# A change to a kernel

A Trainium2 kernel in Tile. Each change is traced through the code before it is run; then its result is given, and at the end why.

## The inputs

From the reference program:

~~~python
D_MODEL = 1024
BATCH = 1
SEQ = 1024
DEPTH = 1
DEC_BATCH = 8
DEC_SEQ = 1
PAST_LEN = 8192
PAGE_SIZE = 128
D_A = D_MODEL
CHUNK = 128
N_GROUPS_A = D_A // CHUNK
GD_A = D_A // N_GROUPS_A
D_B = D_MODEL
POOL_WINDOWS = (2, 4, 8, 16)
N_GROUPS_B = len(POOL_WINDOWS)
GD_B = D_B // N_GROUPS_B
POOL_BUF = max(POOL_WINDOWS) - 1
PLE_DIM = 256
EPS = 1e-6
SPLITS = (D_A, 2 * D_A, 3 * D_A, 3 * D_A + D_B, 3 * D_A + 2 * D_B, 3 * D_A + 2 * D_B + D_MODEL)
D_IN = 3 * D_A + 2 * D_B + 2 * D_MODEL
kernel_name = "gated_chunk_gmlp_pool_hybrid_step"
_drawn_inputs = setup_inputs
def setup_inputs(seed: int = 0) -> dict:
    key = jax.random.key(seed)
    ks = jax.random.split(key, 32)
    f32 = jnp.float32
    nrm = lambda k, shape, s: jax.random.normal(k, shape, f32) * s
    return {
        "x_prompt": nrm(ks[0], (BATCH, SEQ, D_MODEL), 1.0),
        "x_sample": nrm(ks[1], (DEC_BATCH, DEC_SEQ, D_MODEL), 1.0),
        "state_pool": nrm(ks[2], (DEPTH, DEC_BATCH, POOL_BUF, D_B), 1.0),
        "p_prompt": nrm(ks[3], (DEPTH, BATCH, SEQ, PLE_DIM), 1.0),
        "p_sample": nrm(ks[4], (DEPTH, DEC_BATCH, DEC_SEQ, PLE_DIM), 1.0),
        "pre_g": 1.0 + nrm(ks[5], (DEPTH, D_MODEL), 0.02),
        "w_in": nrm(ks[6], (DEPTH, D_MODEL, D_IN), D_MODEL ** -0.5),
        "ln_g": 1.0 + nrm(ks[7], (DEPTH, D_A), 0.02),
        "ln_b": nrm(ks[8], (DEPTH, D_A), 0.02),
        "w_s": nrm(ks[9], (DEPTH, N_GROUPS_A, CHUNK, CHUNK), CHUNK ** -0.5),
        "b_s": 1.0 + nrm(ks[10], (DEPTH, N_GROUPS_A, CHUNK), 0.02),
        "w_pool": nrm(ks[11], (DEPTH, N_GROUPS_B, GD_B, GD_B), GD_B ** -0.5),
        "pool_scale": 1.0 + nrm(ks[12], (DEPTH, D_B), 0.02),
        "w_pa": nrm(ks[13], (DEPTH, D_A, D_MODEL), D_A ** -0.5),
        "w_pb": nrm(ks[14], (DEPTH, D_B, D_MODEL), D_B ** -0.5),
        "w_out": nrm(ks[15], (DEPTH, D_MODEL, D_MODEL), D_MODEL ** -0.5),
        "post_g": 1.0 + nrm(ks[16], (DEPTH, D_MODEL), 0.02),
        "w_ple": nrm(ks[17], (DEPTH, PLE_DIM, D_MODEL), PLE_DIM ** -0.5),
        "w_pg": nrm(ks[18], (DEPTH, D_MODEL, D_MODEL), D_MODEL ** -0.5),
        "ple_in_g": 1.0 + nrm(ks[19], (DEPTH, D_MODEL), 0.02),
        "ple_out_g": 1.0 + nrm(ks[20], (DEPTH, D_MODEL), 0.02),
    }
def setup_inputs(seed=0):
    import zlib
    import numpy as np
    out = dict(_drawn_inputs(seed))
    spreads = {}
    factors = {'ln_g': 8.01,
     'ln_b': 8.462,
     'b_s': 33.898,
     'pool_scale': 23.579,
     'post_g': 13.128,
     'ple_in_g': 29.597,
     'ple_out_g': 19.795}
    for name, (base, spread) in spreads.items():
        noise = np.random.default_rng([zlib.crc32(name.encode()), seed]).standard_normal(out[name].shape)
        drawn = base * np.exp(spread * noise) if base else spread * noise
        out[name] = __import__('jax').numpy.asarray(drawn.astype(out[name].dtype))
    for name, factor in factors.items():
        out[name] = (out[name] * factor).astype(out[name].dtype)
    return out
~~~

## The kernel

This version passes the check below. Lines that stand in the diff are not repeated here, as marked.

~~~python
from contextlib import ExitStack
import concourse.bass as bass
import concourse.tile as tile
from concourse import mybir
from concourse._compat import with_exitstack
from concourse.masks import make_identity
F32 = mybir.dt.float32
F32R = mybir.dt.float32r
BF16 = mybir.dt.bfloat16
AF = mybir.ActivationFunctionType
ALU = mybir.AluOpType
P = 128
D = 1024
NB = D // P
SEQ = 1024
NS = 8
T = SEQ + NS
NJ = 3
JW = T // NJ
HALF = 512
EPS = 1e-6
POOL_BUF = 15
WINDOWS = (2, 4, 8, 16)
PLE = 256
SLOTS = 52
U0, V0, ZA0, XB0, ZB0, GA0, GB0 = (i * D for i in range(7))
@with_exitstack
def tile_hybrid_step(
    ctx: ExitStack,
    tc: tile.TileContext,
    x_prompt, x_sample, state_pool, p_prompt, p_sample, pre_g, w_in, ln_g, ln_b,
    w_s, b_s, w_pool, pool_scale, w_pa, w_pb, w_out, post_g, w_ple, w_pg,
    ple_in_g, ple_out_g,
    y_prompt, y_sample, o_chunk_v, o_pool, o_schunk_v, o_spool,
):
    nc = tc.nc
    cpool = ctx.enter_context(tc.tile_pool(name="consts", bufs=1))
    spool = ctx.enter_context(tc.tile_pool(name="slots", bufs=SLOTS))
    small = ctx.enter_context(tc.tile_pool(name="small", bufs=48))
    psum = ctx.enter_context(tc.tile_pool(name="psum", bufs=8, space=bass.MemoryType.PSUM))
    x_prompt, p_prompt, y_prompt = x_prompt[0], p_prompt[0, 0], y_prompt[0]
    x_sample, p_sample, y_sample = x_sample[:, 0], p_sample[0, :, 0], y_sample[:, 0]
    w_in, w_pa, w_pb, w_out, w_ple, w_pg = w_in[0], w_pa[0], w_pb[0], w_out[0], w_ple[0], w_pg[0]
    w_s, b_s, w_pool, state = w_s[0], b_s[0], w_pool[0], state_pool[0]
    n_name = [0]
    def slot(name, shape=(P, T), dt=F32):
        n_name[0] += 1
        return spool.tile(list(shape), dt, tag="slot", name=f"{name}_{n_name[0]}", bufs=SLOTS,
                          padded_shape=None)
    def sm(name):
        n_name[0] += 1
        return small.tile([P, 1], F32, tag="sm", name=f"{name}_{n_name[0]}")
    def bank(name):
        n_name[0] += 1
        return psum.tile([P, 512], F32, tag="bank", name=f"{name}_{n_name[0]}")
    f32 = lambda ap: ap.bitcast(F32)
    def split(src, hi, lo):
        nc.scalar.activation(out=hi, in_=src, func=AF.Copy)
        nc.vector.tensor_tensor(out=lo, in0=src, in1=f32(hi), op=ALU.subtract)
    def dma(out, in_):
        nc.sync.dma_start(out=out, in_=in_)
    ident = cpool.tile([P, P], F32, tag="ident", name="ident")
    make_identity(nc, ident)
    mhalf = cpool.tile([P, 1], F32, tag="mhalf", name="mhalf")
    nc.gpsimd.memset(mhalf, -0.5)
    rc = cpool.tile([P, POOL_BUF], F32, tag="rc", name="rc")
    for j in range(POOL_BUF):
        nc.gpsimd.memset(rc[:, j : j + 1], 1.0 / (j + 1))
    junk = cpool.tile([P, D], BF16, tag="junk", name="junk")
    def rstd(parts, n=P):
        t = sm("ms")
        if len(parts) == 2:
            s = sm("ss")
            nc.gpsimd.tensor_tensor(out=s[:n], in0=parts[0][:n], in1=parts[1][:n], op=ALU.add)
        else:
            s = parts[0]
        nc.gpsimd.tensor_scalar(out=t[:n], in0=s[:n], scalar1=1.0 / D, scalar2=EPS,
                                op0=ALU.mult, op1=ALU.add)
        r = sm("rstd")
        nc.gpsimd.tensor_tensor(out=r[:n], in0=t[:n], in1=mhalf[:n], op=ALU.pow)
        return r
    def square_sum(src, n=P):
        s = sm("ssq")
        nc.scalar.activation(out=junk[:n, : src.shape[1]], in_=src, func=AF.Square, accum_out=s[:n])
        return s
    class Moving:
# ... lines 87 to 101 stand in the diff
        for k in range(w.nk):
            wh, wl = w.at(n, k)
            nc.tensor.matmul(ps, hi(k), wh, start=k == 0, stop=False)
            nc.tensor.matmul(ps, hi(k), wl, start=False, stop=False)
            nc.tensor.matmul(ps, lo(k), wh, start=False, stop=k == w.nk - 1)
    def sample_matmul(st, w, n):
        ps = bank("sps")
        for k in range(w.nk):
            wh, wl = w.at(n, k)
            nc.tensor.matmul(ps, st[:, k, :], wh, start=k == 0, stop=False)
            nc.tensor.matmul(ps, st[:, k, :], wl, start=False, stop=k == w.nk - 1)
        low = slot("slow", (P, HALF))
        nc.scalar.activation(out=low[:NS, :], in_=ps[32 : 32 + NS, :], func=AF.Copy)
        full = slot("sfull", (P, HALF))
        nc.vector.tensor_tensor(out=full[:NS, :], in0=ps[:NS, :], in1=low[:NS, :], op=ALU.add)
        return full
    def transposed_split(ps, gain, hi, lo):
        if gain is None:
            nc.scalar.activation(out=hi, in_=ps, func=AF.Copy)
            nc.vector.tensor_tensor(out=lo, in0=ps, in1=f32(hi), op=ALU.subtract)
        else:
            nc.scalar.activation(out=hi, in_=ps, func=AF.Copy, scale=gain)
            nc.vector.scalar_tensor_tensor(out=lo, in0=ps, scalar=gain, in1=f32(hi),
                                           op0=ALU.mult, op1=ALU.subtract)
    def transpose_pair(srcs, hi, lo, t0, gains, nk):
        n = len(srcs) * P
        for k2 in range(0, nk, 2):
            ps = bank("pst")
            for kk in range(2):
                for i, s in enumerate(srcs):
                    o = kk * n + i * P
                    nc.tensor.transpose(ps[:, o : o + P], s[:, (k2 + kk) * P : (k2 + kk + 1) * P], ident)
            for kk in range(2):
                k = k2 + kk
                transposed_split(ps[:, kk * n : (kk + 1) * n], gains[k],
                                 hi[k][:, t0 : t0 + n], lo[k][:, t0 : t0 + n])
    def sample_stationary(src, gains, nk):
        st = slot("sst", (P, nk, P), F32R)
        nc.gpsimd.memset(f32(st), 0.0)
        for k4 in range(0, nk, 4):
            m = min(4, nk - k4)
            ps = bank("psst")
            for kk in range(m):
                nc.tensor.transpose(ps[:, kk * P : (kk + 1) * P],
                                    src[:, (k4 + kk) * P : (k4 + kk + 1) * P], ident)
            for kk in range(m):
# ... lines 148 to 207 stand in the diff
        nm = sm("nmean")
        nc.gpsimd.tensor_scalar(out=nm[:n], in0=s[:n], scalar1=-1.0 / D, scalar2=None, op0=ALU.mult)
        ssq = sm("vssq")
        nc.scalar.activation(out=junk[:n], in_=v[:n], func=AF.Square, bias=nm[:n], accum_out=ssq[:n])
        r = rstd([ssq], n)
        nc.vector.tensor_scalar(out=v[:n], in0=v[:n], scalar1=nm[:n], scalar2=r[:n],
# ... lines 214 to 249 stand in the diff
        for n in range(2):
            full = sample_matmul(xst, wv, n)
            s = sm("svs")
            nc.scalar.activation(out=v[:NS, n * HALF : (n + 1) * HALF], in_=full[:NS, :],
                                 func=AF.Gelu_apprx_tanh, accum_out=s[:NS])
# ... lines 255 to 260 stand in the diff
                             start=True, stop=True)
# ... lines 262 to 295 stand in the diff
            self.src, self.nk, self.rhs, self.done = src, nk, rhs, done
    def start_load(u):
        u.raw = slot("wraw", (P, u.nk, P))
        dma(u.raw, u.src.rearrange("(k p) m -> p k m", p=P))
    def start_split(u):
        u.hi = slot("whi", (P, u.nk, P), F32R)
        u.lo = slot("wlo", (P, u.nk, P), F32R)
        split(u.raw, u.hi, u.lo)
    def products(u):
        hi, lo = u.rhs()
        ps = [bank("acc") for _ in range(NJ)]
        for k in range(u.nk):
            for i, (w, x) in enumerate(((u.hi, hi), (u.hi, lo), (u.lo, hi))):
                for j in range(NJ):
                    nc.tensor.matmul(ps[j][:, :JW], w[:, k, :], x[k][:, j * JW : (j + 1) * JW],
                                     start=k == 0 and i == 0, stop=k == u.nk - 1 and i == 2)
        return [p[:, :JW] for p in ps]
    def js(t, j):
        return t[:, j * JW : (j + 1) * JW]
    def activated(ps, func, name):
        t = slot(name)
        for j in range(NJ):
            nc.scalar.activation(out=js(t, j), in_=ps[j], func=func)
        return t
    def mul(out, a, b):
        nc.vector.tensor_tensor(out=out, in0=a, in1=b, op=ALU.mult)
    def split_tile(src, name):
        hi, lo = slot(name + "h", dt=F32R), slot(name + "l", dt=F32R)
        split(src, hi, lo)
        return hi, lo
    x_rhs = lambda: (xh, xl)
    inp = lambda c0, b: w_in[:, c0 + b * P : c0 + (b + 1) * P]
    gates = {}
    ya_h, ya_l = [None] * NB, [None] * NB
    yb_h, yb_l = [None] * NB, [None] * NB
    m1 = [None] * NB
    def do_u(b):
        def done(ps):
            gates["u", b] = activated(ps, AF.Gelu_apprx_tanh, "u")
        return Unit(inp(U0, b), NB, x_rhs, done)
    def do_za(b):
        def done(ps):
            z = activated(ps, AF.Silu, "za")
            g = gates.pop(("u", b))
            mul(g, g, z)
            mul(g, g, smix[b])
            ya_h[b], ya_l[b] = split_tile(g, "ya")
        return Unit(inp(ZA0, b), NB, x_rhs, done)
    def do_gate(c0, b, key):
        def done(ps):
            gates[key, b] = activated(ps, AF.Sigmoid, key)
        return Unit(inp(c0, b), NB, x_rhs, done)
    def do_pa(b):
        def done(ps):
            m1[b] = gates.pop(("ga", b))
            for j in range(NJ):
                mul(js(m1[b], j), ps[j], js(m1[b], j))
# ... lines 353 to 358 stand in the diff
            levels = w.bit_length() - 1
            if b == 0:
                st = slot("state", (P, D))
                dma(st[: NS * POOL_BUF], state.rearrange("b r d -> (b r) d"))
                state_sb["s"] = st
                state_sb["tail"] = slot("tail", (P, D))
            if b % 2 == 0:
                m = small.tile([P, NS], F32, tag="mask", name=f"mask{b}", bufs=2)
                nc.gpsimd.memset(m, 1.0)
                nc.gpsimd.affine_select(out=m, in_=m, pattern=[[-POOL_BUF, NS]], compare_op=ALU.is_ge,
                                        fill=0.0, base=w - 1 - POOL_BUF, channel_multiplier=1)
                nc.gpsimd.affine_select(out=m, in_=m, pattern=[[POOL_BUF, NS]], compare_op=ALU.is_ge,
                                        fill=0.0, base=POOL_BUF - 1, channel_multiplier=-1)
                state_sb["m"] = m
            x = activated(ps, AF.Copy, "xb")
            n = NS * POOL_BUF
# ... lines 375 to 383 stand in the diff
            for lev in range(levels):
                d = 1 << lev
                o = free.pop(0)
                nc.vector.tensor_tensor(out=o[:, d:SEQ], in0=s[:, d:SEQ], in1=s[:, : SEQ - d], op=ALU.add)
                nc.gpsimd.tensor_copy(out=o[:, :d], in_=s[:, :d])
                if s is not x:
                    free.append(s)
                s = o
            nc.vector.tensor_tensor(out=s[:, SEQ:T], in0=sp[:, :NS], in1=x[:, SEQ:T], op=ALU.add)
            fix = small.tile([P, POOL_BUF], F32, tag="fix", name=f"fix{b}", bufs=2)
            nc.vector.tensor_tensor(out=fix[:, : w - 1], in0=s[:, : w - 1], in1=rc[:, : w - 1], op=ALU.mult)
            nc.vector.scalar_tensor_tensor(out=s, in0=s, scalar=1.0 / w, in1=x,
                                           op0=ALU.mult, op1=ALU.subtract)
# ... lines 397 to 406 stand in the diff
            gates["zb", b] = activated(ps, AF.Silu, "zb")
        return Unit(inp(ZB0, b), NB, x_rhs, done)
    def do_mix(b):
        g, half = divmod(b, 2)
# ... lines 411 to 430 stand in the diff
    for b in range(NB):
# ... lines 432 to 568 stand in the diff
_OUTS = [((1, 1024, 1024), 'float32'), ((8, 1, 1024), 'float32'), ((1, 1, 128, 1024), 'float32'),
         ((1, 1, 15, 1024), 'float32'), ((1, 8, 1, 1024), 'float32'), ((1, 8, 15, 1024), 'float32')]
def kernel(**inputs):
    import numpy as _np
    import concourse.bacc as _bacc
    import concourse.tile as _tile
    from concourse import mybir as _mybir
    from concourse.bass_utils import run_bass_kernel_spmd as _run
    nc = _bacc.Bacc("TRN2", target_bir_lowering=False, num_devices=1, dynamic_dma_scratch_size=1024)
    arrays, args = {}, []
    for name in _INS:
        a = _np.ascontiguousarray(inputs[name])
        arrays[f"in_{name}_dram"] = a
        args.append(nc.dram_tensor(f"in_{name}_dram", a.shape, _mybir.dt.from_np(a.dtype), kind="ExternalInput").ap())
# ... lines 583 to 589 stand in the diff
~~~

## The check

Each version is built for the chip and then run in the instruction-level simulator with its race detector on. The run must end, and the outputs must be finite and agree with the reference within bounds. A version can fail by a data race, a semaphore race, a deadlock, NaN or inf, wrong values, a read of memory that it has not written, or a refusal by the build. The simulator fills memory that was never written with NaN and refuses most reads of bytes that still belong to an earlier tile. Tile gives a tile its slot at its first write; tiles of one tag take their slots in the order in which the code first writes them, while other ready work may be reordered; a deadlock over slots is found when the kernel is built.

## Change 1, to the kernel above

~~~diff
--- before.py
+++ after.py
@@ -87,15 +87,20 @@
         def __init__(self, src, nk, name):
             self.src, self.nk, self.name = src, nk, name
             self.raw, self.hi, self.lo = {}, {}, {}
-        def load(self, n):
+        def fetch(self, n):
             for kk in range(self.nk // 2):
-                r = slot(f"{self.name}raw", (P, 2, HALF))
+                r = self.raw[n, kk] = slot(f"{self.name}raw", (P, 2, HALF))
                 dma(r, self.src[kk * 2 * P : (kk + 1) * 2 * P, n * HALF : (n + 1) * HALF]
                     .rearrange("(k p) m -> p k m", p=P))
+        def cut(self, n):
+            for kk in range(self.nk // 2):
                 hi = slot(f"{self.name}hi", (P, 2, HALF), F32R)
                 lo = slot(f"{self.name}lo", (P, 2, HALF), F32R)
-                split(r, hi, lo)
+                split(self.raw.pop((n, kk)), hi, lo)
                 self.hi[n, kk], self.lo[n, kk] = hi, lo
+        def drop(self, n):
+            for kk in range(self.nk // 2):
+                del self.hi[n, kk], self.lo[n, kk]
         def at(self, n, k):
             return self.hi[n, k // 2][:, k % 2, :], self.lo[n, k // 2][:, k % 2, :]
     def token_matmul(ps, hi, lo, w, n):
@@ -148,60 +153,57 @@
                 transposed_split(ps[:, kk * P : kk * P + NS], gains[k4 + kk],
                                  st[:, k4 + kk, :NS], st[:, k4 + kk, 32 : 32 + NS])
         return st
-    def normed(src_dram, n=P):
+    def loaded(src_dram, n=P):
         xt = slot("x", (P, D))
         if n < P:
             nc.gpsimd.memset(xt, 0.0)
         dma(xt[:n], src_dram)
+        return xt
+    def norm(xt, n=P):
         r = rstd([square_sum(xt[:n], n)], n)
         nc.vector.tensor_scalar_mul(xt[:n], xt[:n], r[:n])
-        return xt
+    def x_pair(pair):
+        return [loaded(x_prompt[t * P : (t + 1) * P, :]) for t in (2 * pair, 2 * pair + 1)]
+    xts = {0: x_pair(0)}
     vecs = cpool.tile([P, P], F32, tag="vecs", name="vecs")
     nc.gpsimd.memset(vecs, 0.0)
-    for i, v in enumerate((pre_g, ple_in_g, pool_scale)):
+    for i, v in enumerate((pre_g, pool_scale)):
         dma(vecs[i * NB : (i + 1) * NB, :], v[0].rearrange("(k p) -> k p", p=P))
-    first = [normed(x_prompt[t * P : (t + 1) * P, :]) for t in range(2)]
     wv = Moving(w_in[:, V0 : V0 + D], NB, "wv")
+    wv.fetch(0)
+    xts[1] = x_pair(1)
+    for xt in xts[0]:
+        norm(xt)
     vps = bank("vecs")
     nc.tensor.transpose(vps[:, :P], vecs, ident)
-    gvec = cpool.tile([P, 3 * NB], F32, tag="gvec", name="gvec")
-    nc.vector.tensor_copy(gvec, vps[:, : 3 * NB])
+    gvec = cpool.tile([P, 2 * NB], F32, tag="gvec", name="gvec")
+    nc.vector.tensor_copy(gvec, vps[:, : 2 * NB])
     col = lambda i, k: gvec[:, i * NB + k : i * NB + k + 1]
     pre_cols = [col(0, k) for k in range(NB)]
-    ple_cols = [col(1, k) for k in range(NB)]
     xh = [slot("xh", dt=F32R) for _ in range(NB)]
     xl = [slot("xl", dt=F32R) for _ in range(NB)]
-    transpose_pair(first, xh, xl, 0, pre_cols, NB)
-    wv.load(0)
-    wv.load(1)
-    def spatial_weights():
-        ws = slot("ws", (P, NB, P))
-        dma(ws, w_s.rearrange("h t s -> t h s"))
-        w00 = cpool.tile([P, NB], F32, tag="w00", name="w00")
-        dma(w00, w_s[:, 0, 0].partition_broadcast(P))
+    def x_transposed(pair):
+        transpose_pair(xts.pop(pair), xh, xl, 2 * pair * P, pre_cols, NB)
+    def row_broadcast(src, name):
+        t = slot(name, (P, D))
+        dma(t, src.partition_broadcast(P))
+        return t
+    def spatial_weights(ws, w00):
         diag = cpool.tile([P, NB, NS], F32, tag="diag", name="diag")
         for h in range(NB):
             nc.gpsimd.tensor_scalar(out=diag[:, h, :], in0=ident[:, :NS], scalar1=w00[:, h : h + 1],
                                     scalar2=None, op0=ALU.mult)
         nc.gpsimd.affine_select(out=ws, in_=ws, pattern=[[0, NB], [-1, P]], compare_op=ALU.is_ge,
                                 fill=0.0, base=0, channel_multiplier=1)
-        wh = slot("wsh", (P, NB, P), F32R)
-        wl = slot("wsl", (P, NB, P), F32R)
+        tiles = []
         for h4 in range(0, NB, 4):
+            w = slot("wst", (P, 4, 2, P), F32R)
             ps = bank("psw")
             for i in range(4):
                 nc.tensor.transpose(ps[:, i * P : (i + 1) * P], ws[:, h4 + i, :], ident)
-            split(ps.rearrange("p (h t) -> p h t", t=P), wh[:, h4 : h4 + 4, :], wl[:, h4 : h4 + 4, :])
-        return wh, wl, diag
-    def row_broadcast(src, name):
-        t = slot(name, (P, D))
-        dma(t, src.partition_broadcast(P))
-        return t
-    lng = row_broadcast(ln_g[0], "lng")
-    lnb = row_broadcast(ln_b[0], "lnb")
-    bsb = row_broadcast(b_s.rearrange("h t -> (h t)"), "bsb")
-    smix = None
-    wsh = wsl = diag = None
+            split(ps.rearrange("p (h t) -> p h t", t=P), w[:, :, 0, :], w[:, :, 1, :])
+            tiles.append(w)
+        return tiles, diag
     def layernorm(v, sums, n=P):
         s = sm("vsum")
         nc.gpsimd.tensor_tensor(out=s[:n], in0=sums[0][:n], in1=sums[1][:n], op=ALU.add)
@@ -214,36 +216,40 @@
                                 op0=ALU.add, op1=ALU.mult)
         nc.vector.tensor_tensor(out=v[:n], in0=v[:n], in1=lng[:n], op=ALU.mult)
         nc.vector.tensor_tensor(out=v[:n], in0=v[:n], in1=lnb[:n], op=ALU.add)
-    def v_half(t, n, v, sums):
+    vt, vsums, vhi = {}, {}, {}
+    def v_half(t, n):
+        if n == 0:
+            vt[t], vsums[t] = slot("v", (P, D), F32R), []
         ps = bank("v")
         cols = slice(t * P, (t + 1) * P)
         token_matmul(ps, lambda k: xh[k][:, cols], lambda k: xl[k][:, cols], wv, n)
         s = sm("vs")
-        nc.scalar.activation(out=v[:, n * HALF : (n + 1) * HALF], in_=ps, func=AF.Gelu_apprx_tanh,
-                             accum_out=s)
-        sums.append(s)
-    def v_finish(t, v, sums):
-        layernorm(v, sums)
+        nc.scalar.activation(out=f32(vt[t])[:, n * HALF : (n + 1) * HALF], in_=ps,
+                             func=AF.Gelu_apprx_tanh, accum_out=s)
+        vsums[t].append(s)
+    def v_finish(t):
+        v = f32(vt[t])
+        layernorm(v, vsums[t])
         if t == NB - 1:
             dma(o_chunk_v[0, 0], v)
-        hi = slot("vh", (P, D), F32R)
-        lo = slot("vl", (P, D), F32R)
-        split(v, hi, lo)
-        return hi, lo
-    def spatial(t, hi, lo):
-        for h4 in range(0, NB, 4):
-            ps = bank("mix")
-            for h in range(h4, h4 + 4):
-                o = ps[:, (h - h4) * P : (h - h4 + 1) * P]
-                c = slice(h * P, (h + 1) * P)
-                nc.tensor.matmul(o, hi[:, c], wsh[:, h, :], start=True, stop=False)
-                nc.tensor.matmul(o, hi[:, c], wsl[:, h, :], start=False, stop=False)
-                nc.tensor.matmul(o, lo[:, c], wsh[:, h, :], start=False, stop=True)
-            for h in range(h4, h4 + 4):
-                nc.vector.tensor_tensor(out=smix[h][:, t * P : (t + 1) * P],
-                                        in0=ps[:, (h - h4) * P : (h - h4 + 1) * P],
-                                        in1=bsb[:, h * P : (h + 1) * P], op=ALU.add)
-    def sample_v(xst):
+        vhi[t] = slot("vh", (P, D), F32R)
+        split(v, vhi[t], vt[t])
+    def spatial(pair):
+        for h in range(NB):
+            w = wst[h // 4][:, h % 4]
+            ps = bank("mix").rearrange("p (t c s) -> p t c s", t=2, c=2)
+            c = slice(h * P, (h + 1) * P)
+            for i in range(2):
+                t = 2 * pair + i
+                nc.tensor.matmul(ps[:, i], vhi[t][:, c], w, start=True, stop=False)
+                nc.tensor.matmul(ps[:, i, 0], vt[t][:, c], w[:, 0], start=False, stop=True)
+            o = smix[h][:, 2 * pair * P : (2 * pair + 2) * P].rearrange("p (t s) -> p t s", t=2)
+            nc.vector.tensor_tensor(out=o, in0=ps[:, :, 0], op=ALU.add,
+                                    in1=bsb[:, c].unsqueeze(1).to_broadcast([P, 2, P]))
+            nc.vector.tensor_tensor(out=o, in0=ps[:, :, 1], in1=o, op=ALU.add)
+        for t in (2 * pair, 2 * pair + 1):
+            del vt[t], vhi[t]
+    def sample_v():
         v = slot("sv", (P, D))
         nc.gpsimd.memset(v, 0.0)
         sums = []
@@ -255,6 +261,8 @@
             sums.append(s)
         layernorm(v, sums, NS)
         dma(o_schunk_v[0, :, 0], v[:NS])
+        return v
+    def sample_spatial(v):
         ps = bank("smix")
         for h in range(NB):
             nc.tensor.matmul(ps[:, h * NS : (h + 1) * NS], v[:, h * P : (h + 1) * P], diag[:, h, :],
@@ -262,34 +270,61 @@
         for h in range(NB):
             nc.vector.tensor_scalar(out=smix[h][:, SEQ:T], in0=ps[:, h * NS : (h + 1) * NS],
                                     scalar1=bsb[:, h * P : h * P + 1], scalar2=None, op0=ALU.add)
-    waiting = []
-    sample_x = normed(x_sample, NS)
-    xst = None
-    for pair in range(NB // 2):
-        toks = (2 * pair, 2 * pair + 1)
-        vs = [(slot("v", (P, D)), []) for _ in toks]
-        if pair == 0:
-            nxt = [normed(x_prompt[t * P : (t + 1) * P, :]) for t in (2, 3)]
-        for t, (v, sums) in zip(toks, vs):
-            v_half(t, 0, v, sums)
-        if pair < NB // 2 - 1:
-            transpose_pair(nxt, xh, xl, (2 * pair + 2) * P, pre_cols, NB)
-            if pair < NB // 2 - 2:
-                nxt = [normed(x_prompt[t * P : (t + 1) * P, :]) for t in (2 * pair + 4, 2 * pair + 5)]
-        if pair == 0:
-            wsh, wsl, diag = spatial_weights()
-            smix = [slot("smix") for _ in range(NB)]
-            xst = sample_stationary(sample_x, pre_cols, NB)
-            for k in range(NB):
-                nc.gpsimd.tensor_copy(out=xh[k][:, SEQ:T], in_=f32(xst[:, k, :NS]))
-                nc.gpsimd.tensor_copy(out=xl[k][:, SEQ:T], in_=f32(xst[:, k, 32 : 32 + NS]))
-        for w in waiting:
-            spatial(*w)
-        for t, (v, sums) in zip(toks, vs):
-            v_half(t, 1, v, sums)
-        if pair == 1:
-            sample_v(xst)
-        waiting = [(t, *v_finish(t, v, sums)) for t, (v, sums) in zip(toks, vs)]
+    x_transposed(0)
+    wv.cut(0)
+    wv.fetch(1)
+    for xt in xts[1]:
+        norm(xt)
+    ws = slot("ws", (P, NB, P))
+    dma(ws, w_s.rearrange("h t s -> t h s"))
+    w00 = cpool.tile([P, NB], F32, tag="w00", name="w00")
+    dma(w00, w_s[:, 0, 0].partition_broadcast(P))
+    lng = row_broadcast(ln_g[0], "lng")
+    lnb = row_broadcast(ln_b[0], "lnb")
+    bsb = row_broadcast(b_s.rearrange("h t -> (h t)"), "bsb")
+    xts[2] = x_pair(2)
+    sample_x = loaded(x_sample, NS)
+    v_half(0, 0)
+    v_half(1, 0)
+    x_transposed(1)
+    wv.cut(1)
+    v_half(2, 0)
+    v_half(3, 0)
+    wst, diag = spatial_weights(ws, w00)
+    v_half(0, 1)
+    v_half(1, 1)
+    for xt in xts[2]:
+        norm(xt)
+    for t in (0, 1):
+        v_finish(t)
+    v_half(2, 1)
+    v_half(3, 1)
+    x_transposed(2)
+    xts[3] = x_pair(3)
+    for t in (2, 3):
+        v_finish(t)
+    smix = [slot("smix") for _ in range(NB)]
+    spatial(0)
+    v_half(4, 0)
+    v_half(5, 0)
+    for xt in xts[3]:
+        norm(xt)
+    norm(sample_x, NS)
+    v_half(4, 1)
+    v_half(5, 1)
+    x_transposed(3)
+    xst = sample_stationary(sample_x, pre_cols, NB)
+    for k in range(NB):
+        nc.gpsimd.tensor_copy(out=xh[k][:, SEQ:T], in_=f32(xst[:, k, :NS]))
+        nc.gpsimd.tensor_copy(out=xl[k][:, SEQ:T], in_=f32(xst[:, k, 32 : 32 + NS]))
+    for t in (4, 5):
+        v_finish(t)
+    spatial(1)
+    sv = sample_v()
+    for t in (6, 7):
+        v_half(t, 0)
+    for t in (6, 7):
+        v_half(t, 1)
     units = []
     class Unit:
         def __init__(self, src, nk, rhs, done):
@@ -353,6 +388,15 @@
         return Unit(w_pa[:, b * P : (b + 1) * P], NB, lambda: (ya_h, ya_l), done)
     state_sb = {}
     q_h, q_l = {}, {}
+    later = []
+    def tail_of(b, x):
+        tail = state_sb["tail"]
+        ps = bank("tail")
+        nc.tensor.transpose(ps[:, :P], x[:, T - P : T], ident)
+        nc.scalar.activation(out=tail[96:P, b * P : (b + 1) * P], in_=ps[96:P, :P], func=AF.Copy)
+        if b == NB - 1:
+            dma(o_pool[0, 0], tail[P - NS - POOL_BUF : P - NS, :])
+            dma(o_spool[0, :, POOL_BUF - 1, :], tail[P - NS : P, :])
     def do_xb(b):
         def done(ps):
             w = WINDOWS[b // 2]
@@ -375,9 +419,7 @@
             sp = bank("state")
             nc.tensor.matmul(sp[:, :NS], state_sb["s"][:n, b * P : (b + 1) * P], state_sb["m"][:n, :],
                              start=True, stop=True)
-            nc.tensor.transpose(sp[:, P : 2 * P], x[:, T - P : T], ident)
-            nc.scalar.activation(out=state_sb["tail"][96:P, b * P : (b + 1) * P],
-                                 in_=sp[96:P, P : 2 * P], func=AF.Copy)
+            later.append(lambda: tail_of(b, x))
             s, free = x, [slot("win")]
             if levels > 1:
                 free.append(slot("win"))
@@ -397,10 +439,6 @@
             nc.vector.tensor_tensor(out=s[:, : w - 1], in0=fix[:, : w - 1], in1=x[:, : w - 1],
                                     op=ALU.subtract)
             q_h[b], q_l[b] = split_tile(s, "q")
-            if b == NB - 1:
-                tail = state_sb["tail"]
-                dma(o_pool[0, 0], tail[P - NS - POOL_BUF : P - NS, :])
-                dma(o_spool[0, :, POOL_BUF - 1, :], tail[P - NS : P, :])
         return Unit(inp(XB0, b), NB, x_rhs, done)
     def do_zb(b):
         def done(ps):
@@ -411,20 +449,34 @@
         def done(ps):
             z = gates.pop(("zb", b))
             for j in range(NJ):
-                nc.vector.scalar_tensor_tensor(out=js(z, j), in0=ps[j], scalar=col(2, b), in1=js(z, j),
+                nc.vector.scalar_tensor_tensor(out=js(z, j), in0=ps[j], scalar=col(1, b), in1=js(z, j),
                                                op0=ALU.mult, op1=ALU.mult)
             yb_h[b], yb_l[b] = split_tile(z, "yb")
         return Unit(w_pool[g][:, half * P : (half + 1) * P], 2,
                     lambda: ([q_h[2 * g], q_h[2 * g + 1]], [q_l[2 * g], q_l[2 * g + 1]]), done)
-    m_h, m_l = [None] * NB, [None] * NB
+    m_h, m_l = {}, {}
+    mst = {}
+    def m_split(b):
+        c, k = divmod(b, 4)
+        if not mst:
+            mst["t"] = slot("mst", (P, NB, P), F32R)
+            nc.gpsimd.memset(f32(mst["t"]), 0.0)
+        for q in range(4):
+            if k == 0 or (c, q) not in m_h:
+                m_h[c, q] = slot("mh", (P, 4, 2 * P), F32R)
+                m_l[c, q] = slot("ml", (P, 4, 2 * P), F32R)
+            split(m1[b][:, q * 2 * P : (q + 1) * 2 * P], m_h[c, q][:, k, :], m_l[c, q][:, k, :])
+        st = mst["t"]
+        split(m1[b][:, SEQ:T], st[:, b, :NS], st[:, b, 32 : 32 + NS])
+        m1[b] = None
     def do_pb(b):
         def done(ps):
             g = gates.pop(("gb", b))
             for j in range(NJ):
                 mul(js(g, j), ps[j], js(g, j))
             nc.vector.tensor_tensor(out=m1[b], in0=m1[b], in1=g, op=ALU.add)
-            if b == NB - 1:
-                m_h[b], m_l[b] = split_tile(m1[b], "m")
+            if b >= NB - 2:
+                m_split(b)
         return Unit(w_pb[:, b * P : (b + 1) * P], NB, lambda: (yb_h, yb_l), done)
     for q in range(0, NB, 2):
         units += [do_u(q), do_u(q + 1), do_za(q), do_za(q + 1)]
@@ -432,137 +484,208 @@
         units += [do_gate(GA0, b, "ga"), do_pa(b)]
     for g in range(0, NB, 2):
         units += [do_xb(g), do_xb(g + 1), do_zb(g), do_zb(g + 1), do_mix(g), do_mix(g + 1)]
-    for b in range(NB):
+    for b in range(NB - 2):
         units += [do_gate(GB0, b, "gb"), do_pb(b)]
+    for b in (NB - 2, NB - 1):
+        units.append(do_gate(GB0, b, "gb"))
+    for b in (NB - 2, NB - 1):
+        units.append(do_pb(b))
     wo = Moving(w_out, NB, "wo")
     LOAD, SPLIT = 2, 1
     for i in range(LOAD):
         start_load(units[i])
     for i in range(SPLIT):
         start_split(units[i])
+    for t in (6, 7):
+        v_finish(t)
+    spatial(2)
     for i, u in enumerate(units):
         if i + LOAD < len(units):
             start_load(units[i + LOAD])
         if i + SPLIT < len(units):
             start_split(units[i + SPLIT])
-        if i == 1:
-            for w in waiting:
-                spatial(*w)
+        if i == len(units) - 2:
+            for b in range(NB - 2):
+                m_split(b)
+            wo.fetch(0)
         if i == len(units) - 1:
-            for b in range(NB - 1):
-                m_h[b], m_l[b] = split_tile(m1[b], "m")
-            wo.load(0)
-        u.done(products(u))
+            wo.cut(0)
+        ps = products(u)
+        for f in later:
+            f()
+        later.clear()
+        u.done(ps)
         if i == 0:
             dma(o_spool[0, :, : POOL_BUF - 1, :], state[:, 1:, :])
-    postb = row_broadcast(post_g[0], "postb")
-    wo.load(1)
-    mst = slot("mst", (P, NB, P), F32R)
-    nc.gpsimd.memset(f32(mst), 0.0)
-    for k in range(NB):
-        nc.gpsimd.tensor_copy(out=mst[:, k, :NS], in_=f32(m_h[k][:, SEQ:T]))
-        nc.gpsimd.tensor_copy(out=mst[:, k, 32 : 32 + NS], in_=f32(m_l[k][:, SEQ:T]))
+            later.append(lambda: (spatial(3), sample_spatial(sv)))
     S = NB
-    groups = [(0, 1), (2, 3, S), (4, 5), (6, 7)]
     rows = lambda t: NS if t == S else P
     x_of = lambda t: x_sample if t == S else x_prompt[t * P : (t + 1) * P, :]
     y_of = lambda t: y_sample if t == S else y_prompt[t * P : (t + 1) * P, :]
-    h_of = {}
     wg = Moving(w_pg, NB, "wg")
-    for gi, group in enumerate(groups):
-        xs = {}
-        parts = {t: [] for t in group}
-        for t in group:
-            xs[t] = slot("xres", (P, D))
-            dma(xs[t][: rows(t)], x_of(t))
-            h_of[t] = slot("h", (P, D))
-        for n in range(2):
-            cols = slice(n * HALF, (n + 1) * HALF)
-            for t in group:
-                r = rows(t)
-                if t == S:
-                    ps = sample_matmul(mst, wo, n)
-                else:
-                    ps = bank("o")
-                    tok = slice(t * P, (t + 1) * P)
-                    token_matmul(ps, lambda k: m_h[k][:, tok], lambda k: m_l[k][:, tok], wo, n)
-                parts[t].append(square_sum(ps[:r, :HALF], r))
-                mul(h_of[t][:r, cols], ps[:r, :HALF], postb[:r, cols])
-            if gi == len(groups) - 1:
-                wg.load(n)
-        for t in group:
-            r = rows(t)
-            rs = rstd(parts[t], r)
-            nc.vector.scalar_tensor_tensor(out=h_of[t][:r], in0=h_of[t][:r], scalar=rs[:r],
-                                           in1=xs[t][:r], op0=ALU.mult, op1=ALU.add)
-    ph = [slot("ph", dt=F32R) for _ in range(2)]
-    pl = [slot("pl", dt=F32R) for _ in range(2)]
-    none = [None] * NB
-    for pair in range(NB // 2):
-        src = []
-        for t in (2 * pair, 2 * pair + 1):
-            pt = slot("p", (P, PLE))
-            dma(pt, p_prompt[t * P : (t + 1) * P, :])
-            src.append(pt)
-        transpose_pair(src, ph, pl, 2 * pair * P, none, 2)
-    psl = slot("psamp", (P, PLE))
-    nc.gpsimd.memset(psl, 0.0)
-    dma(psl[:NS], p_sample)
-    pst = sample_stationary(psl, none, 2)
     we = Moving(w_ple, 2, "we")
-    we.load(0)
-    we.load(1)
-    outb = row_broadcast(ple_out_g[0], "outb")
-    def gate_input(t):
+    postb = row_broadcast(post_g[0], "postb")
+    wo.fetch(1)
+    h_of, o_parts = {}, {}
+    def out_half(t, n):
+        r = rows(t)
+        cols = slice(n * HALF, (n + 1) * HALF)
+        if n == 0:
+            h_of[t], o_parts[t] = slot("h", (P, D)), []
+        if t == S:
+            ps = sample_matmul(mst["t"], wo, n)
+        else:
+            ps = bank("o")
+            tok = slice(t % 2 * P, (t % 2 + 1) * P)
+            token_matmul(ps, lambda k: m_h[k // 4, t // 2][:, k % 4, tok],
+                         lambda k: m_l[k // 4, t // 2][:, k % 4, tok], wo, n)
+        o_parts[t].append(square_sum(ps[:r, :HALF], r))
+        mul(h_of[t][:r, cols], ps[:r, :HALF], postb[:r, cols])
+    def out_finish(t):
+        r = rows(t)
+        xs = slot("xres", (P, D))
+        dma(xs[:r], x_of(t))
+        rs = rstd(o_parts[t], r)
+        nc.vector.scalar_tensor_tensor(out=h_of[t][:r], in0=h_of[t][:r], scalar=rs[:r], in1=xs[:r],
+                                       op0=ALU.mult, op1=ALU.add)
+    hn_of, ready = {}, {}
+    def gate_norm(t):
         r = rows(t)
         h = h_of[t]
         rs = rstd([square_sum(h[:r], r)], r)
-        hn = slot("hn", (P, D))
+        hn = hn_of[t] = slot("hn", (P, D))
         if t == S:
             nc.gpsimd.memset(hn, 0.0)
-        nc.vector.tensor_scalar_mul(hn[:r], h[:r], rs[:r])
+        nc.vector.scalar_tensor_tensor(out=hn[:r], in0=h[:r], scalar=rs[:r], in1=pleb[:r],
+                                       op0=ALU.mult, op1=ALU.mult)
+    def gate_input(t):
+        hn = hn_of.pop(t)
         if t == S:
-            return sample_stationary(hn, ple_cols, NB), None
+            ready[t] = sample_stationary(hn, [None] * NB, NB), None
+            return
         hi = slot("hth", (P, NB, P), F32R)
         lo = slot("htl", (P, NB, P), F32R)
         for k4 in range(0, NB, 4):
             ps = bank("pht")
-            for k in range(k4, k4 + 4):
-                nc.tensor.transpose(ps[:, (k - k4) * P : (k - k4 + 1) * P], hn[:, k * P : (k + 1) * P], ident)
-            for k in range(k4, k4 + 4):
-                transposed_split(ps[:, (k - k4) * P : (k - k4 + 1) * P], ple_cols[k], hi[:, k, :], lo[:, k, :])
-        return hi, lo
-    ready = {t: gate_input(t) for t in groups[0]}
-    for gi, group in enumerate(groups):
-        parts = {t: [] for t in group}
-        ge = {t: slot("ge", (P, D)) for t in group}
+            for k in range(4):
+                nc.tensor.transpose(ps[:, k * P : (k + 1) * P], hn[:, (k4 + k) * P : (k4 + k + 1) * P], ident)
+            split(ps.rearrange("p (k t) -> p k t", t=P), hi[:, k4 : k4 + 4], lo[:, k4 : k4 + 4])
+        ready[t] = hi, lo
+    ph, pl = [None] * 2, [None] * 2
+    def embedding_inputs():
+        praw = slot("p", (P, NB, P)), slot("p", (P, NB, P))
+        psl = slot("psamp", (P, PLE))
+        nc.gpsimd.memset(psl, 0.0)
+        for i in range(2):
+            dma(praw[i], p_prompt[:, i * P : (i + 1) * P].rearrange("(t p) c -> p t c", p=P))
+        dma(psl[:NS], p_sample)
+        we.fetch(0)
+        we.fetch(1)
+        for i in range(2):
+            ph[i], pl[i] = slot("ph", dt=F32R), slot("pl", dt=F32R)
+            for t4 in range(0, NB, 4):
+                ps = bank("pp")
+                for t in range(4):
+                    nc.tensor.transpose(ps[:, t * P : (t + 1) * P], praw[i][:, t4 + t, :], ident)
+                c = slice(t4 * P, (t4 + 4) * P)
+                split(ps, ph[i][:, c], pl[i][:, c])
+        st = sample_stationary(psl, [None] * 2, 2)
+        we.cut(0)
+        we.cut(1)
+        return st
+    ge, g_parts = {}, {}
+    def gate_half(t, n):
+        r = rows(t)
+        cols = slice(n * HALF, (n + 1) * HALF)
+        if n == 0:
+            ge[t], g_parts[t] = slot("ge", (P, D)), []
+        hi, lo = ready[t]
+        if t == S:
+            pe = sample_matmul(pst, we, n)
+            pg = sample_matmul(hi, wg, n)
+        else:
+            pg, pe = bank("pg"), bank("pe")
+            tok = slice(t * P, (t + 1) * P)
+            token_matmul(pe, lambda k: ph[k][:, tok], lambda k: pl[k][:, tok], we, n)
+            token_matmul(pg, lambda k: hi[:, k, :], lambda k: lo[:, k, :], wg, n)
+        g = ge[t][:r, cols]
+        nc.scalar.activation(out=g, in_=pg[:r, :HALF], func=AF.Sigmoid)
+        mul(g, pe[:r, :HALF], g)
+        g_parts[t].append(square_sum(g, r))
+        mul(g, g, outb[:r, cols])
+    def gate_finish(t):
+        r = rows(t)
+        rs = rstd(g_parts[t], r)
+        g = ge.pop(t)
         for n in range(2):
             cols = slice(n * HALF, (n + 1) * HALF)
-            for t in group:
-                r = rows(t)
-                hi, lo = ready[t]
-                if t == S:
-                    pg = sample_matmul(hi, wg, n)
-                    pe = sample_matmul(pst, we, n)
-                else:
-                    pg, pe = bank("pg"), bank("pe")
-                    tok = slice(t * P, (t + 1) * P)
-                    token_matmul(pg, lambda k: hi[:, k, :], lambda k: lo[:, k, :], wg, n)
-                    token_matmul(pe, lambda k: ph[k][:, tok], lambda k: pl[k][:, tok], we, n)
-                g = ge[t][:r, cols]
-                nc.scalar.activation(out=g, in_=pg[:r, :HALF], func=AF.Sigmoid)
-                mul(g, pe[:r, :HALF], g)
-                parts[t].append(square_sum(g, r))
-                mul(g, g, outb[:r, cols])
-            if n == 0 and gi + 1 < len(groups):
-                for t in groups[gi + 1]:
-                    ready[t] = gate_input(t)
-        for t in group:
-            r = rows(t)
-            rs = rstd(parts[t], r)
-            nc.vector.scalar_tensor_tensor(out=ge[t][:r], in0=ge[t][:r], scalar=rs[:r],
-                                           in1=h_of[t][:r], op0=ALU.mult, op1=ALU.add)
-            dma(y_of(t), ge[t][:r])
+            nc.vector.scalar_tensor_tensor(out=g[:r, cols], in0=g[:r, cols], scalar=rs[:r],
+                                           in1=h_of[t][:r, cols], op0=ALU.mult, op1=ALU.add)
+            dma(y_of(t)[:, cols], g[:r, cols])
+    for t in range(NB):
+        out_half(t, 0)
+        if t == 1:
+            wo.cut(1)
+    out_half(S, 0)
+    wo.drop(0)
+    wg.fetch(0)
+    pleb = row_broadcast(ple_in_g[0], "pleb")
+    for t in range(2):
+        out_half(t, 1)
+    wg.cut(0)
+    for t in range(2):
+        out_finish(t)
+    for t in range(2):
+        gate_norm(t)
+    for t in (2, 3):
+        out_half(t, 1)
+    for t in range(2):
+        gate_input(t)
+    for t in (4, 5, S):
+        out_half(t, 1)
+    for t in (2, 3):
+        out_finish(t)
+    pst = embedding_inputs()
+    outb = row_broadcast(ple_out_g[0], "outb")
+    for t in (6, 7):
+        out_half(t, 1)
+    for t in (S, 4, 5):
+        out_finish(t)
+    wg.fetch(1)
+    for t in (0, 1):
+        gate_half(t, 0)
+    wg.cut(1)
+    for t in (6, 7):
+        out_finish(t)
+    for t in (2, 3, S):
+        gate_norm(t)
+    for t in (2, 3, S):
+        gate_input(t)
+    for t in (2, 3, S):
+        gate_half(t, 0)
+    for t in (0, 1):
+        gate_half(t, 1)
+        gate_finish(t)
+    for t in (4, 5):
+        gate_norm(t)
+    for t in (4, 5):
+        gate_input(t)
+    for t in (2, 3, S):
+        gate_half(t, 1)
+        gate_finish(t)
+    for t in (6, 7):
+        gate_norm(t)
+    gate_half(4, 0)
+    for t in (6, 7):
+        gate_input(t)
+    gate_half(5, 0)
+    for t in (4, 5):
+        gate_half(t, 1)
+        gate_finish(t)
+    for t in (6, 7):
+        for n in range(2):
+            gate_half(t, n)
+        gate_finish(t)
 _INS = ['x_prompt', 'x_sample', 'state_pool', 'p_prompt', 'p_sample', 'pre_g', 'w_in', 'ln_g', 'ln_b',
         'w_s', 'b_s', 'w_pool', 'pool_scale', 'w_pa', 'w_pb', 'w_out', 'post_g', 'w_ple', 'w_pg',
         'ple_in_g', 'ple_out_g']
@@ -583,7 +706,7 @@
     for i, (shape, dtype) in enumerate(_OUTS):
         dt = _mybir.dt.from_np(_np.dtype(dtype))
         args.append(nc.dram_tensor(f"out_{i}_dram", shape, dt, kind="ExternalOutput").ap())
-    with _tile.TileContext(nc) as tc:
+    with _tile.TileContext(nc, linearize=True) as tc:
         tile_hybrid_step(tc, *args)
     r = _run(nc, [arrays], core_ids=[0])
     return tuple(r.results[0][f"out_{i}_dram"] for i in range(len(_OUTS)))
~~~

### Trace

1. Hunks in diff order.
- `Moving`: `load` becomes `fetch` (raw tiles, DMA), `cut` (hi/lo tiles, split), `drop`. Tag "slot".
- `normed` becomes `loaded` plus `norm`; `x_pair` added; `vecs` and `gvec` shrink to two vectors.
- `spatial_weights` gives two `wst` tiles of (P, 4, 2, P); `lng`, `lnb`, `bsb` are loaded later.
- `v_half`, `v_finish`, `spatial(pair)`: `vt` is F32R and becomes the low part in place; one PSUM bank per head holds two tokens by two parts.
- `sample_v` is split; the pair loop is unrolled by hand.
- `later` and `tail_of`; `m_split` with (P, 4, 2P) tiles; order of the last units.
- The output and gate phases are rewritten with finer calls and row gain `pleb`.
- `TileContext(nc, linearize=True)`.

2. `gvec`. `vecs` rows 0..15 hold `pre_g` and `pool_scale`. `col(0, k)` reads columns 0..7, and `col(1, b)` in `do_mix` reads 8..15. `gvec` has 16 columns, copied from `vps[:, : 2 * NB]`. The third vector moves to `pleb`, multiplied along rows in `gate_norm`, and the transposes then use no gain. The product is the same.

3. PSUM bits in `spatial`. For h=0, does the second `start=True` spoil token 0? Token 0 writes columns 0..255 with start, and the low matmul adds onto 0..127. Then token 1 starts on columns 256..511. The Trainium skill's PSUM page states that a first matmul clears bits over the whole bank but not data. Token 0 needs no more additions by then, so its sum stays. The two vector adds each take one PSUM input, as that page requires. The output is `bsb + part 0`, then `+ part 1`: hi·wh + lo·wh + hi·wl. Correct.

4. In-place split. `split(v, vhi[t], vt[t])` has `v = f32(vt[t])`. ScalarE writes `vhi` from v, then VectorE writes v minus hi onto the same addresses, element for element. Overlap is exact and `tensor_tensor` has no 2-port mode. The t=7 DMA of v to `o_chunk_v` precedes the overwrite in code, and Tile orders a read before the later write. Closes.

5. `m_split`. At `i == len(units) - 2`, b=0..5 are split; `do_pb(5)` is done by then. b=0 and b=4 have k=0 and create four hi and four lo tiles each; b=6 gives c=1, k=2, keys present; b=7 gives k=3. All 16 tiles are filled before `out_half`. The stationary `mst` is zeroed first, with columns 0..7 and 32..39 then written. Closes.

6. `tail_of`. `later` is run after `products` of the next unit and before its `done`. The lambda holds b and x of its own call of `done`, so no late binding. The last xb (b=7) is followed by zb units, so it is flushed. `x` is read-only in the window code. Closes.

7. Slots. Tag "slot" has `bufs=SLOTS` with `SLOTS = 52`, untouched by the diff. Every tile takes one slot from its first write until its last access. Running the schedule with live counts:
- `xts[0]` 2; `wv.fetch(0)` 4, total 6; `xts[1]`, 8.
- `x_transposed(0)` first writes 16 `xh`/`xl` and ends `xts[0]`: 22.
- `wv.cut(0)` adds 8, ends 4 raw: 26. `wv.fetch(1)`: 30.
- `ws` 31; `lng`, `lnb`, `bsb` 34; `xts[2]` 36; `sample_x` 37.
- `v_half(0,0)`, `v_half(1,0)`: 39. `x_transposed(1)` ends two: 37. `wv.cut(1)`: 41.
- `vt[2]`, `vt[3]`: 43. `spatial_weights` adds two `wst`, ends `ws`: 44.
- `v_finish(0)`, `(1)` add `vhi[0..1]`: 46.
- `x_transposed(2)` ends two: 44; `xts[3]`: 46. `v_finish(2)`, `(3)`: 48.

8. Cross-check of the 48 before `spatial(0)`: `xh`/`xl` 16; `wv` hi/lo of both halves 16; `lng`, `lnb`, `bsb` 3; `sample_x` 1; `vt[0..3]` 4; `vhi[0..3]` 4; `wst` 2; `xts[3]` 2. Sum 48. Both counts agree.

9. Now `spatial(0)`. Each h first writes `smix[h]`: h=0 gives 49, h=1 gives 50, h=2 gives 51, h=3 gives 52. At h=4 a fifth is needed. Does any holder end before it? `vt[0]`, `vt[1]`, `vhi[0]`, `vhi[1]` are still read by the matmuls of h=5, 6, 7. `vt[2..3]`, `vhi[2..3]` and `wst` are read by `spatial(1)`. `wv` and `xh`/`xl` are read by `v_half(4, 0)` and `v_half(4, 1)`, `lng` and `lnb` by `v_finish(4)`, `bsb` by later `spatial` calls, `xts[3]` by `norm`, `sample_x` by `norm(sample_x, NS)`. None ends.

10. Could reordering rescue it? With free order, the matmuls of h=4..7 could run ahead into other PSUM banks (eight bufs), ending four tiles: 48 − 4 + 8 = 52, an exact fit. The changed context line says `linearize=True`, whose name indicates that code order is kept. In that order the `tensor_tensor` that first writes `smix[4]` stands ahead of the h=5 matmul. The slot waits for reads that stand behind the waiting write: a cycle.

11. The next place has the same pressure. After `spatial(0)` even the exact fit holds 52: 16 + 16 + 3 + 1 + 4 + 2 + 2 + 8. `v_half(4, 0)` then first writes `vt[4]`, a 53rd tile, while `xts[3]` ends only at `x_transposed(3)`, after `v_half(5, 1)`. In code order this also has no free slot.

12. Later phase, brief. After the first output half: `m` 16, `mst` 1, `wo` 16, `postb` 1, `h` 9, total 43. The first `wo` half then ends, giving 35; with `wg` raw and `pleb` this is 40. No overflow there.

13. Weighing. The arithmetic, PSUM groups and operands close. The slot demand exceeds 52 at `smix[4]`, and again at `vt[4]`, with every holder read later in the kept order. The forecast is a slot deadlock found at build. The remaining doubt is whether `linearize` really keeps code order during slot allocation; under free order both places could be squeezed through.

Verdict before the run: it deadlocks (chance of passing: 17 in 100).

### Result

The version deadlocked.

~~~text
DeadlockException: Deadlock detected!
Tile smix_137_656 (needed by I-693, InstTensorTensor from kernel.py::247) is waiting for a slot of tag 'slot' of pool 'slots' (bufs=52); all of that tag's slots are held by bsb_57_227, lnb_56_225, lng_55_223, smix_133_652, smix_134_653, smix_135_654, smix_136_655, v_61_236, v_64_264, v_79_344, v_82_372, vh_104_507, vh_110_523, vh_126_633, vh_132_649, wst_85_410, wst_87_418, wvhi_36_181, wvhi_38_185, wvhi_40_189, wvhi_42_193, wvhi_71_328, wvhi_73_332, wvhi_75_336, wvhi_77_340, wvlo_37_182, wvlo_39_186, wvlo_41_190, wvlo_43_194, wvlo_72_329, wvlo_74_333, wvlo_76_337, wvlo_78_341, x_119_616, x_12 [cut]
If the tiles on a line above must be live at the same time, raise bufs= for their tag or give some of them another tag.
  line 709, in kernel: with _tile.TileContext(nc, linearize=True) as tc:
~~~

## Trying a fix

Step 9 found this fault: `smix_137`, needed by I-693, is its fifth `smix` tile. The message, cut after `x_12`, names as holders `smix_133` to `smix_136` and the tiles step 8 counts. With `bufs=52`, `spatial(0)` must start from 45 held, not 48.

~~~diff
--- before.py
+++ after.py
@@ -284,5 +284,4 @@
     bsb = row_broadcast(b_s.rearrange("h t -> (h t)"), "bsb")
     xts[2] = x_pair(2)
-    sample_x = loaded(x_sample, NS)
     v_half(0, 0)
     v_half(1, 0)
@@ -301,5 +300,4 @@
     v_half(3, 1)
     x_transposed(2)
-    xts[3] = x_pair(3)
     for t in (2, 3):
         v_finish(t)
@@ -308,4 +306,7 @@
     v_half(4, 0)
     v_half(5, 0)
+    spatial(1)
+    xts[3] = x_pair(3)
+    sample_x = loaded(x_sample, NS)
     for xt in xts[3]:
         norm(xt)
@@ -318,8 +319,7 @@
         nc.gpsimd.tensor_copy(out=xh[k][:, SEQ:T], in_=f32(xst[:, k, :NS]))
         nc.gpsimd.tensor_copy(out=xl[k][:, SEQ:T], in_=f32(xst[:, k, 32 : 32 + NS]))
+    sv = sample_v()
     for t in (4, 5):
         v_finish(t)
-    spatial(1)
-    sv = sample_v()
     for t in (6, 7):
         v_half(t, 0)
~~~

Starting from 45, `smix[6]` makes 52; the h=7 matmuls end four tiles before `smix[7]`. `spatial(1)` after `v_half(5, 0)` leaves 47, and the late loads make 50. `sample_v` would have reached 53 after `v_finish`; ahead of it, it peaks at 51. `vt[7]` makes 52, as does the sample's first `gate_half`. The risk is these exact fits, should a release come late, or a numeric fault never yet simulated. The counts close everywhere, so passing is likely. Chance of passing: 84 in 100.

The patched version was refused by the build.

~~~text
DOES NOT COMPILE: [INTERNAL_ERROR] [NCC_INLA001] Unhandled exception with message: === BIR verification failed ===
Reason: Instruction output is consumed by FP32r matmult I-655 but is not rounded to FP32r
Instruction: I-260
Opcode: Activation
Instruction Source: (Activation: I-260)Source Kernel "kernel:"File "kernel.py",line 227
Output index: 0
Argument AP:
Access Pattern: [[1024,128],[1,512]]
Offset: 0
Memory Location: {v_60_233}@SB<0,70720>(128x4096)#Internal DebugInfo: <v_60_233||[128, 1024]>
[cut]
~~~

### A second try, on top of the first

The first fault is gone: the build got past slot allocation, and a fault that the deadlock had hidden shows. I-260, the Activation at line 227, writes 512 fp32 columns of `v_60_233`; matmul I-655 reads that tile as FP32r. The lines are the GELU through `f32(vt[t])` in `v_half` and the low matmul in `spatial`. Change 1 made `vt[t]` an F32R tile and let `split(v, vhi[t], vt[t])` overwrite it. The rounding subtraction does come between, yet the verifier rejects the earlier unrounded write to the same tile. Rounding the GELU itself would lose the low part. The repair must keep the unrounded values in a plain F32 tile and give the low part its own F32R tile. The in-place `layernorm` writes go the same way; the `f32` memsets of stationary tiles, also in the passing kernel, can stay.

~~~diff
--- before.py
+++ after.py
@@ -220,18 +220,19 @@
     def v_half(t, n):
         if n == 0:
-            vt[t], vsums[t] = slot("v", (P, D), F32R), []
+            vt[t], vsums[t] = slot("v", (P, D)), []
         ps = bank("v")
         cols = slice(t * P, (t + 1) * P)
         token_matmul(ps, lambda k: xh[k][:, cols], lambda k: xl[k][:, cols], wv, n)
         s = sm("vs")
-        nc.scalar.activation(out=f32(vt[t])[:, n * HALF : (n + 1) * HALF], in_=ps,
+        nc.scalar.activation(out=vt[t][:, n * HALF : (n + 1) * HALF], in_=ps,
                              func=AF.Gelu_apprx_tanh, accum_out=s)
         vsums[t].append(s)
     def v_finish(t):
-        v = f32(vt[t])
+        v = vt[t]
         layernorm(v, vsums[t])
         if t == NB - 1:
             dma(o_chunk_v[0, 0], v)
         vhi[t] = slot("vh", (P, D), F32R)
+        vt[t] = slot("vl", (P, D), F32R)
         split(v, vhi[t], vt[t])
     def spatial(pair):
~~~

Both operands of the low matmul now come from tiles written only by rounding instructions, and `v` ends at the subtraction. Each `v_finish` needs one slot more for a moment: for tokens 4 and 5 the count goes from 48 to a peak of 51 and settles at 50. Before `spatial(0)` it is still 45, and `vt[7]` still makes 52. What remains is a verifier objection elsewhere or a numeric fault, since no simulation has run yet. Chance of passing: 85 in 100.

The patched version passed the check.

The run confirms that a plain F32 `v` and its own `vl` tile satisfy the verifier, and that the outputs are right in the simulator; the patched version was not run on a chip. Together the patches cure both faults for the check. They give up the in-place low part and the earlier loads of `xts[3]` and `sample_x`. `sample_v` ahead of `v_finish` mends a further place, by count only; no run tested that move alone.

## Why change 1 failed

The deciding rule is that a tile takes its slot at its first write, as the check's description says, and holds it to its last access. The second half is stated there no more than in the message, but the count made under it agrees with the holders. That `linearize=True` keeps code order is likely.

Before the change, the same count gave 46 ahead of the first `spatial`. It wrote four `smix` tiles, 50, and then ran the matmuls of the other four heads, which ended that token's `vh` and `vl`. The last four `smix` made 52.

The second fault has its own rule, which the verifier's message gives: what an FP32r matmul consumes must be rounded to FP32r by the instruction that writes it. Here it was applied to an earlier write that a rounding one fully replaces. It is not applied to every write: the zero memsets through `f32` on stationary tiles stand in both versions that passed. The old code kept to it, with `v` in F32 and both parts in F32R tiles of their own.

On a chip. The build stops while the instructions are being ordered, so no program exists and nothing reaches a chip.

The trace in hindsight. The forecast was right. Step 9 decided it, with steps 7 and 8. The readable part of the message lists 33 holders before the `x` tiles; three `x` and 16 `xh`/`xl` make 52. Step 10 guessed from a name that `linearize=True` keeps code order; the blocked instruction fits this, and the patched version passes with the line kept. Whether the failing layout would build in free order stays open, not run. Step 11's second shortage, at `vt[4]`, is absent from the patched version: 49 are held there, and `vt[4]` and `vt[5]` make 51. The trace did not count `sample_v`, which in the failing order needs 53. Step 12's "No overflow there" holds, but its count stops at 40 before `wg.cut(0)`; the full count reaches 52, an exact fit. Step 4's "Closes" holds for the order of the bytes, but it did not ask whether the verifier accepts the unrounded write. Step 13's claim that the operands close is false for the same reason.

To carry over. When a change moves loads or finishing steps earlier in a single-tag pool and also fixes the instruction order, count the live tiles at each first write, and check that some holder's last read stands before the write that finds the pool full. When it also reuses a tile in place, check whether the verifier's rounding rule accepts the earlier, unrounded writes to a tile that an FP32r matmul reads, even where a rounding write replaces them.
